# A change to a kernel

A Trainium2 kernel in Tile. Each change is traced through the code before it is run; then its result is given, and at the end why.

## The inputs

From the reference program:

~~~python
D_MODEL = 2048
BATCH = 1
SEQ = 256
DEPTH = 1
ATT_HEADS = 16
ATT_KV_HEADS = 2
HEAD_DIM = 64
ATT_WIDTH = ATT_HEADS * HEAD_DIM
KV_WIDTH = ATT_KV_HEADS * HEAD_DIM
GROUP = ATT_HEADS // ATT_KV_HEADS
WINDOW = 128
BLOCK = 128
ROT_DIM = HEAD_DIM // 4
ROPE_THETA = 500000.0
HG_HEADS = 8
HG_EXPAND = 128
HG_HEAD_V = 128
HG_F_WIDTH = HG_HEADS * HG_EXPAND
HG_V_WIDTH = HG_HEADS * HG_HEAD_V
CHUNK = 64
N_LB = DEPTH + 1
FFN_HIDDEN = ((8 * D_MODEL // 3 + 255) // 256) * 256
N_MOD = 6
IN_COLS = ATT_WIDTH + 2 * KV_WIDTH + 2 * HG_F_WIDTH + 2 * HG_V_WIDTH + 2 * D_MODEL
EPS = 1e-6
DEPTH_2 = 2
N_MIXERS = 2
GRID_W = 64
N_META = 16
NORM_EPS = 1e-6
ATTN_HEADS = 16
ATTN_KV_HEADS = 8
ATTN_GROUP = ATTN_HEADS // ATTN_KV_HEADS
ATTN_HEAD_DIM = 128
ATTN_WIDTH = ATTN_HEADS * ATTN_HEAD_DIM
ATTN_KV_WIDTH = ATTN_KV_HEADS * ATTN_HEAD_DIM
ATTN_IN = 2 * ATTN_WIDTH + 2 * ATTN_KV_WIDTH
Q_BLOCK = 128
ROPE_THETA_2 = 10000.0
ROPE_AXIS_DIM = ATTN_HEAD_DIM // 2
GLA_HEADS = 4
def setup_inputs(seed=0):
    out = dict(first_inputs(seed))
    for name, value in second_inputs(seed + 1).items():
        if name != "x":
            out[name + "_2"] = value
    return out
def setup_inputs(seed=0):
    import zlib
    import numpy as np
    out = dict(_drawn_inputs(seed))
    spreads = {}
    factors = {'hg_lower_bounds': 2.785,
     'attn_q_norm_2': 8.0,
     'attn_k_norm_2': 8.0,
     'gla_o_norm_2': 26.086,
     'post_norm_2': 2.746}
    for name, (base, spread) in spreads.items():
        noise = np.random.default_rng([zlib.crc32(name.encode()), seed]).standard_normal(out[name].shape)
        drawn = base * np.exp(spread * noise) if base else spread * noise
        out[name] = __import__('jax').numpy.asarray(drawn.astype(out[name].dtype))
    for name, factor in factors.items():
        out[name] = (out[name] * factor).astype(out[name].dtype)
    return out
~~~

## The kernel

This version passes the check below. Parts that the changes do not touch are left out, as marked.

~~~python
from contextlib import ExitStack
import concourse.bass as bass
import concourse.tile as tile
from concourse import mybir
from concourse._compat import with_exitstack
F32 = mybir.dt.float32
F32R = mybir.dt.float32r
I32 = mybir.dt.int32
U8 = mybir.dt.uint8
AF = mybir.ActivationFunctionType
ALU = mybir.AluOpType
AX = mybir.AxisListType
PSUM = bass.MemoryType.PSUM
D = 2048
S = 256
META = 16
T2 = S + META
KT = D // 128
# ... lines 19 to 37 stand in the diff
    _n += _w
NVEC = _n
_FCOLS = {}
_n = 0
for _name, _w in [("ident", 128), ("ones", 128), ("perm1", 128), ("perm2", 128), ("cos2", T2),
                  ("sin2", T2), ("invf", 1), ("esel", 15)]:
    _FCOLS[_name] = (_n, _w)
    _n += _w
NFC = _n
NUC = 8 * 128 + 64
def _tile_chunks(ap, nk):
# ... lines 49 to 56 stand in the diff
    for n in range(KT):
        plan += _tile_chunks(a["w_out"][n], KT)
    plan += [a["w_fwave"][k] for k in range(KT)]
    i = 0
    for gi, gn in enumerate(FGROUPS):
# ... lines 62 to 74 left out
def body(ctx, tc, a, out, dbg=None):
    nc = tc.nc
    ctx.enter_context(tc.manual_schedule())
    cst = ctx.enter_context(tc.tile_pool(name="cst", bufs=1))
    wraw = ctx.enter_context(tc.tile_pool(name="wraw", bufs=NRAW))
    whp = ctx.enter_context(tc.tile_pool(name="whp", bufs=NSPLIT))
    wlp = ctx.enter_context(tc.tile_pool(name="wlp", bufs=NSPLIT))
# ... lines 82 to 85 left out
    ps = ctx.enter_context(tc.tile_pool(name="ps", bufs=8, space=PSUM))
    def bank(name):
        return ps.tile([128, 512], F32, tag="b", name=name)
    def slot(name, dt=F32):
        return slp.tile([128, 4 * T2], dt, tag="s", name=name)
    def slot4(name, dt=F32):
        return slot(name, dt)[:, :4 * S].rearrange("p (a t) -> p a t", a=4)
    def tiles(name, n, T, dt=F32):
        sl = {}
        class Lazy:
            def __getitem__(self, i):
# ... lines 97 to 102 stand in the diff
    def t2(name="t2", n=2, T=S):
        return t2p.tile([128, 2 * T2], F32, tag="t", name=name)[:, :n * T].rearrange(
            "p (a t) -> p a t", a=n)
    def small(name, n):
        return sm.tile([128, n], F32, tag=name, name=name)
    tt = nc.vector.tensor_tensor
    stt = nc.vector.scalar_tensor_tensor
    ts = nc.vector.tensor_scalar
    act = nc.scalar.activation
# ... lines 112 to 128 stand in the diff
    def C(name, i=0, n=None):
        o, w = _FCOLS[name]
        n = w - i if n is None else n
        return fc[:, o + i:o + i + n]
    ident = C("ident")
    ones = C("ones")
    identr = cst.tile([128, 128], F32R, name="identr")
# ... lines 136 to 143 stand in the diff
    raws, splits = {}, {}
    ptr = dict(dma=0, hi=0, lo=0, use=0)
    def dma_chunks(upto):
        while ptr["dma"] < min(upto, len(plan)):
            i = ptr["dma"]
            n = plan[i].shape[1]
            raws[i] = wraw.tile([128, CW], F32, tag="raw", name="raw")
            nc.sync.dma_start(out=raws[i][:, :n], in_=plan[i])
            ptr["dma"] += 1
    def split_hi(upto):
        while ptr["hi"] < min(upto, len(plan)):
# ... lines 155 to 157 left out
            wh = whp.tile([128, CW], F32R, tag="wh", name="wh")
# ... lines 159 to 161 left out
    def split_lo(upto):
        while ptr["lo"] < min(upto, len(plan)):
# ... lines 164 to 166 left out
            wl = wlp.tile([128, CW], F32R, tag="wl", name="wl")
# ... lines 168 to 171 left out
    def next_chunk():
        i = ptr["use"]
        ptr["use"] += 1
        split_lo(i + 1)
        split_hi(i + NSPLIT)
        return splits.pop(i)
    def later_chunks():
        i = ptr["use"]
        split_lo(i + NSPLIT - 1)
        dma_chunks(i + NSPLIT + 1)
    def mm3(o, wh, wl, xh, xl, first, last, skip=False):
        kw = dict(skip_group_check=True) if skip else {}
        nc.tensor.matmul(o, lhsT=wh, rhs=xh, start=first, stop=False, **kw)
# ... lines 185 to 192 stand in the diff
        try:
            return next(item[1])
# ... lines 195 to 210 stand in the diff
    def run(nk, hi, lo, T, evac, n):
        acc = bank("acc")
        kc = nk if nk <= 8 else nk // 2
        for k0 in range(0, nk, kc):
            wh, wl = next_chunk()
            for kk in range(kc):
                ks = slice(kk * 128, (kk + 1) * 128)
# ... lines 218 to 220 left out
            budget = kc * T * 3 / 2400.0 - kc * 128 / 960.0 - 0.07
# ... lines 222 to 224 left out
    def rsqrt(v, r, t):
        ts(out=t.bitcast(I32), in0=v.bitcast(I32), scalar1=1, scalar2=None,
           op0=ALU.arith_shift_right)
        ts(out=r.bitcast(I32), in0=t.bitcast(I32), scalar1=-1, scalar2=0x5F3759DF,
           op0=ALU.mult, op1=ALU.add)
        for _ in range(3):
            stt(out=t, in0=r, scalar=-0.5, in1=v, op0=ALU.mult, op1=ALU.mult)
            tt(out=t, in0=t, in1=r, op=ALU.mult)
            stt(out=r, in0=t, scalar=1.5, in1=r, op0=ALU.add, op1=ALU.mult)
# ... lines 234 to 237 left out
        ts(out=v[:, :nf], in0=src[:, :nf], scalar1=1.0 / width, scalar2=1e-6, op0=ALU.mult,
           op1=ALU.add)
# ... lines 240 to 243 left out
    def rstd_rows(acc, T, width):
        bl = blocks(T)
        n = len(bl)
        st = bank("st")
        v, r, w = small("rv", 4), small("rr", 4), small("rw", 4)
        for i, (o, m) in enumerate(bl):
            nc.tensor.matmul(st[:m, i:i + 1], lhsT=acc[:, o:o + m], rhs=ones[:, 0:1], start=True,
                             stop=True)
        if T % 128:
            nc.vector.memset(v, 1.0)
        mean_eps(v, st, T, 1, width)
        rsqrt(v[:, :n], r[:, :n], w[:, :n])
        dg = t2("dg", 3, 128)
        for i, (o, m) in enumerate(bl):
            ts(out=dg[:m, i, :m], in0=ident[:m, :m], scalar1=r[:m, i:i + 1], scalar2=None,
               op0=ALU.mult)
        yield 1.3
        rb = bank("rb")
        for i, (o, m) in enumerate(bl):
            nc.tensor.matmul(rb[:, o:o + m], lhsT=ones[:m, :], rhs=dg[:m, i, :m], start=True,
                             stop=True)
        return rb
    def now(gen):
        while True:
            try:
                next(gen)
            except StopIteration as e:
                return e.value
    def rstd_heads(ss, nh, T, back=True):
# ... lines 273 to 295 left out
    def pair(hi, lo, t, scale=None):
# ... lines 297 to 301 left out
        pair_lo(hi, lo, t, scale)
        yield 0.34
    def pair_lo(hi, lo, t, scale=None):
        if scale is None:
            tt(out=lo, in0=t, in1=hi.bitcast(F32), op=ALU.subtract)
# ... lines 307 to 460 stand in the diff
        ang, trn = t1("ang"), t1("trn")
        posi = t1("posi").bitcast(I32)
        nc.scalar.dma_start(out=posi, in_=a["pos"].partition_broadcast(128))
        yield 0.0
        nc.vector.tensor_copy(ang, posi)
        ts(out=ang, in0=ang, scalar1=C("invf"), scalar2=None, op0=ALU.mult)
        ts(out=trn, in0=ang, scalar1=0.15915494309189535, scalar2=12582912.0, op0=ALU.mult,
           op1=ALU.add)
        ts(out=trn, in0=trn, scalar1=12582912.0, scalar2=None, op0=ALU.subtract)
        yield 0.8
        for part in (6.25, 0.033203125, -1.7817820413520692e-05):
            stt(out=ang, in0=trn, scalar=-part, in1=ang, op0=ALU.mult, op1=ALU.add)
        ts(out=ang, in0=ang, scalar1=3.1415925, scalar2=-3.1415925, op0=ALU.min, op1=ALU.max)
# ... lines 474 to 479 stand in the diff
        run(KT, H1[0], H1[1], S, evac, n)
# ... lines 481 to 486 stand in the diff
            ts(out=Pg[:, i], in0=Pg[:, i], scalar1=lbt[:, 4, n:n + 1], scalar2=lbt[:, 3, n:n + 1],
               op0=ALU.mult, op1=ALU.add)
        key = slot4("key")
        S0 = slot("S0")[:, :1024].rearrange("p (h b t) -> p h b t", h=4, b=2)
# ... lines 491 to 496 left out
        def scores(lhs, rhs):
            out_ = []
            for pr in range(2):
                sb = bank("hgs")
                for i in range(4):
                    hd, b = pr * 2 + i // 2, i % 2
                    sl = slice(b * 128, (b + 1) * 128)
# ... lines 504 to 514 left out
        for lev in range(8):
# ... lines 516 to 537 left out
            if lev:
                tt(out=Rv[:, :, 0, :], in0=Rv[:, :, 0, :], in1=kv[:, :, 0, :], op=ALU.mult)
# ... lines 540 to 545 stand in the diff
                             rhs=Rt[:, i, 128:256], start=True, stop=True)
# ... lines 547 to 553 stand in the diff
                hd = pr * 2 + i
                o = ob[:, i * S:(i + 1) * S]
                vt = vtok[g][:, hd]
                nc.tensor.matmul(o[:, 0:128], lhsT=vt[:, 0], rhs=S0[:, hd, 0], start=True,
                                 stop=True)
                nc.tensor.matmul(o[:, 128:256], lhsT=vt[:, 0], rhs=SX[:, hd], start=True,
                                 stop=False)
# ... lines 561 to 567 stand in the diff
        ss = bank("hgq")
        for i in range(4):
            nc.tensor.matmul(ss[:4, :S], lhsT=C("esel", 7 - i, 4), rhs=sq[:, i], start=(i == 0),
                             stop=(i == 3))
        hr = yield from rstd_heads(ss, 4, S)
        for i in range(4):
            rb = bank("hrb")
            nc.tensor.matmul(rb[:, :S], lhsT=ident[:4, i:i + 1].to_broadcast([4, 128]), rhs=hr,
                             start=True, stop=True)
# ... lines 577 to 582 stand in the diff
            yield 0.0
# ... lines 584 to 615 stand in the diff
        for tb in range(2):
            w = 128 * (tb + 1)
            sc = bank("asc")
            m = maskr[:, 256 - w:].unsqueeze(1).to_broadcast([128, 2, w])
            nc.tensor.matmul(sc[:, :2 * w].rearrange("p (i w) -> p i w", i=2), lhsT=identr, rhs=m,
# ... lines 621 to 634 left out
        ts(out=mx[:, :, :, 2], in0=mx[:, :, :, 1], scalar1=-1.0, scalar2=None, op0=ALU.mult)
# ... lines 636 to 638 left out
        for tb in range(2):
            sv = two("s", tb)
            for i in range(2):
# ... lines 642 to 647 stand in the diff
        yield 0.3
        for tb in range(2):
# ... lines 650 to 653 left out
        for tb in range(2):
            w = 128 * (tb + 1)
            tp = bank("atp")
# ... lines 657 to 677 left out
        for i in range(2):
            pair_lo(oah[jq * 2 + i][p0], oal[jq * 2 + i][p0], ob[p0, i * S:(i + 1) * S])
        att["live"] -= 1
        yield 0.7
    def evac_gh(n, p):
# ... lines 683 to 701 stand in the diff
    gat = tiles("gat", 2 * KT, S)
    def evac_gate(n, p):
        act(out=gat[n], in_=p, func=AF.Tanh, scale=0.5)
    def proj(n):
        y2 = []
        for oph, opl in ((oah, oal), (ohh, ohl)):
            wh, wl = next_chunk()
            yb = bank("yp")
            for k in range(8):
                ks = slice(k * 128, (k + 1) * 128)
# ... lines 712 to 714 left out
            if len(y2) == 1:
                ta = t1()
                stt(out=ta, in0=gat[2 * n], scalar=1.0, in1=y2[0], op0=ALU.add, op1=ALU.mult)
                bg_step(1.0)
            else:
                tb = t1()
                stt(out=tb, in0=gat[2 * n + 1], scalar=1.0, in1=y2[1], op0=ALU.add, op1=ALU.mult)
# ... lines 722 to 734 stand in the diff
    dump("ohh", ohh[3].bitcast(F32))
    dump("mgh", hh[3][:, :S].bitcast(F32))
    def add_sq(acc, sq, n):
# ... lines 738 to 742 left out
    def evac_y(y, acc, T):
        def evac(n, p):
            nc.scalar.copy(y[n], p)
            sq = t1("sq", T)
# ... lines 747 to 752 left out
        tt(out=t, in0=rb[:, :T], in1=y[k], op=ALU.mult)
        stt(out=x[k][:, t0:], in0=t, scalar=col, in1=x[k][:, t0:], op0=ALU.mult, op1=ALU.add)
    def next_layer(y, yacc, Ty, ycol, Tx, xcol, G, T, evac):
        rb = now(rstd_rows(yacc, Ty, D))
        st = bank("xst")
        accs = [bank("wave") for _ in range(G)]
# ... lines 759 to 766 left out
        for k in range(KT):
# ... lines 768 to 770 left out
            wh, wl = next_chunk()
            for g in range(G):
                ks = slice(g * 128, (g + 1) * 128)
# ... lines 774 to 779 left out
        ts(out=v, in0=st[:, :Tx], scalar1=1.0 / D, scalar2=1e-6, op0=ALU.mult, op1=ALU.add)
        rsqrt(v, r2[:, :Tx], w)
        for g in range(G):
            evac(g, accs[g][:, :T])
    finish("pair")
# ... lines 785 to 792 stand in the diff
    ffs = {}
# ... lines 794 to 799 left out
        tt(out=t, in0=p[:, :S], in1=r2[:, :S], op=ALU.mult)
# ... lines 801 to 806 left out
        stt(out=m, in0=t, scalar=cc, in1=m, op0=ALU.add, op1=ALU.mult)
# ... lines 808 to 810 left out
        while j not in ffs:
            yield 0.0
        stt(out=t, in0=t, scalar=cc, in1=ffs.pop(j), op0=ALU.add, op1=ALU.mult)
# ... lines 814 to 827 left out
    def y2_sq(n):
        sq = t1("sq")
# ... lines 830 to 832 left out
    for gi, gn in enumerate(FGROUPS):
        zz["h"], zz["l"] = tiles("zh", gn, S, F32R), tiles("zl", gn, S, F32R)
        n0 = 0
        if gi == 0:
# ... lines 837 to 842 stand in the diff
        finish("ff")
        zh, zl = zz["h"], zz["l"]
        for n in range(KT):
            run(gn, lambda k: zh[k], lambda k: zl[k], S, evac_part(gi), n)
    ada_finish()
    finish("y")
    T = T2
# ... lines 850 to 858 left out
        tt(out=t, in0=p, in1=r2[:, r], op=ALU.mult)
        return t
    def rope2(t, dst):
# ... lines 862 to 864 left out
        tt(out=u, in0=pq[:, :T], in1=C("sin2"), op=ALU.mult)
        tt(out=t, in0=t, in1=C("cos2"), op=ALU.mult)
        tt(out=dst, in0=t, in1=u, op=ALU.add)
    def key_head(n, t):
        sq = t1("sq", T)
        act(out=sq, in_=t, func=AF.Square)
# ... lines 871 to 876 stand in the diff
        rope2(t, kk2[n])
        yield 1.05
# ... lines 879 to 884 stand in the diff
                             start=True, stop=True)
            tt(out=kk2[i], in0=rb[:, :T], in1=kk2[i], op=ALU.mult)
# ... lines 887 to 901 left out
    def query_head(n, t):
        sq = t1("sq", T)
# ... lines 904 to 911 left out
        r = yield from rstd_heads(ss, 1, T, back=False)
# ... lines 913 to 918 stand in the diff
            sc = bank("sc2")
            nc.tensor.matmul(sc[:m, :T], lhsT=q[:, o:o + m], rhs=kk2[j], start=True, stop=True)
            scs.append(sc)
        for b, (o, m) in enumerate(tbs):
# ... lines 923 to 928 left out
        for b, (o, m) in enumerate(tbs):
            pe = t1("pe", T)
# ... lines 931 to 936 stand in the diff
        for b, (o, m) in enumerate(tbs):
            ts(out=pts[b][:m], in0=pts[b][:m], scalar1=mx[:m, b, 3:4], scalar2=None, op0=ALU.mult)
        yield 0.9
        pt = slot("pt")[:, :3 * T].rearrange("p (b t) -> p b t", b=3)
        for sb, (so, sn) in enumerate(tbs):
            tp = bank("tp2")
# ... lines 943 to 967 left out
        stt(out=t, in0=t, scalar=1.0, in1=g, op0=ALU.add, op1=ALU.mult)
        yield 0.35
        while n not in oo:
            yield 0.0
        tt(out=t, in0=t, in1=oo.pop(n), op=ALU.mult)
# ... lines 973 to 1020 left out
        stt(out=fl(N), in0=fl(N), scalar=0.0, in1=fl(E), op0=ALU.min, op1=ALU.subtract)
# ... lines 1022 to 1025 left out
    def gla_scores(hd):
        while hd not in Ns:
# ... lines 1028 to 1046 left out
        tt(out=N[:, 2:4, R], in0=graw, in1=N[:, 2:4, R], op=ALU.subtract)
# ... lines 1048 to 1050 left out
        tt(out=Qi.rearrange("p a (n c) -> p a n c", c=64), in0=Nc,
           in1=Nc[:, :, :, 31:32].to_broadcast([128, 4, 4, 64]), op=ALU.subtract)
        yield 1.1
        act(out=Ki, in_=Qi, func=AF.Exp, scale=-1.0 / 16)
        act(out=Qi, in_=Qi, func=AF.Exp, scale=1.0 / 16)
        yield 0.0
        for d in range(2):
            sl = slice(2 * d, 2 * d + 2)
# ... lines 1059 to 1064 stand in the diff
            blk, hf = ch // 2, ch % 2
            rows = slice(64 * hf, 64 * hf + 64)
            cs = slice(ch * 64, ch * 64 + 64)
            c0 = blk * S + blk * 128 + 64 * hf
# ... lines 1069 to 1075 left out
        for h in (64, 128):
# ... lines 1077 to 1079 left out
            tl = tot[:, :, 0:nb]
            tt(out=tl, in0=gv[:, :, :, 0, h - 1], in1=v[:, 2:4, :, 0, h - 1], op=ALU.subtract)
            tl = tl.unsqueeze(3).to_broadcast([128, 2, nb, h])
# ... lines 1083 to 1117 left out
        tt(out=km, in0=N[:, 0:2, 15:16].to_broadcast([128, 2, 16]), in1=N[:, 0:2, 0:16],
           op=ALU.subtract)
# ... lines 1120 to 1123 left out
        tt(out=km, in0=km, in1=kx[:, :, 0:16], op=ALU.mult)
        tt(out=qm, in0=qm, in1=q, op=ALU.mult)
# ... lines 1126 to 1134 left out
        for hf in range(2):
            rows = slice(64 * hf, 64 * hf + 64)
            for blk in range(2):
                c0 = blk * 128 + 64 * hf
# ... lines 1139 to 1144 stand in the diff
            vbs[hd] = (slot("vAB")[:, :1024].rearrange("p (a d) -> p a d", a=2),
                       t2("vM", 4, 128)[:16].rearrange("p a t -> p (a t)"))
        vb, vM = vbs[hd]
        cs = slice(n * 128, (n + 1) * 128)
# ... lines 1149 to 1155 left out
    def gla_out(hd):
        while hd not in SSs:
# ... lines 1158 to 1160 left out
        acc = t1("oacc")
# ... lines 1162 to 1172 left out
        rb = yield from rstd_rows(acc, S, 512)
# ... lines 1174 to 1179 left out
        tt(out=lr, in0=p, in1=r2, op=ALU.mult)
# ... lines 1181 to 1211 left out
        stt(out=t, in0=t, scalar=1.0, in1=g, op0=ALU.add, op1=ALU.mult)
# ... lines 1213 to 1215 left out
        tt(out=t, in0=t, in1=gouts[n // 4][:, n % 4], op=ALU.mult)
# ... lines 1217 to 1237 left out
    rb = now(rstd_rows(yacc, S, D))
# ... lines 1239 to 1241 left out
def _pack(np, w, cols):
    K = w.shape[0]
    kt = K // 128
    v = w.reshape(kt, 128, w.shape[1])
    out = np.zeros((len(cols), 128, kt, 128), w.dtype)
    for i, c in enumerate(cols):
        for dst, src, n in c:
            out[i, :, :, dst:dst + n] = v[:, :, src:src + n].transpose(1, 0, 2)
    return out.reshape(len(cols), 128, kt * 128)
# ... lines 1251 to 1255 left out
    return [[(0, start + i * 128, 128)] for i in range(n)]
def _layout(inp):
# ... lines 1258 to 1279 stand in the diff
    wf = f["w_ffn_in"][0]
    cols = [t for p in zip(_full(0, 44), _full(HID, 44)) for t in p]
    a["w_fwave"] = _wave(np, wf, cols[:GF])
    a["w_ffn_in"] = _pack(np, wf, cols[GF:])
    k0 = 0
# ... lines 1285 to 1287 left out
    cols = _full(2048, 8) + _full(3072, 8)
# ... lines 1289 to 1296 left out
    cols = [[(0, 6144, 16), (32, 6160, 16)]]
    for h in range(5):
        if h < 4:
            cols += _full(h * 256, 2) + _full(1024 + h * 256, 2) + _full(2048 + h * 512, 4)
        if h >= 1:
            cols += _full(4096 + (h - 1) * 512, 4)
    a["gla_wave"] = _wave(np, f["gla_w_in_2"][0], cols[:G2])
    a["gla_w_in"] = _pack(np, f["gla_w_in_2"][0], cols[G2:])
# ... lines 1305 to 1311 stand in the diff
                 qn=col(f["attn_q_norm_2"][0]), kn=col(f["attn_k_norm_2"][0]),
                 gkb=col(f["gla_gk_bias_2"][0]), gon=col(f["gla_o_norm_2"][0]),
                 sink=np.broadcast_to(f["attn_sinks"][0], (128, 16)))
    a["vec"] = np.concatenate([parts[n] for n in _VCOLS], axis=1)
# ... lines 1316 to 1351 left out
        same = (sidx // (2 * h)) == (tidx // (2 * h))
# ... lines 1353 to 1371 left out
~~~

## The check

Each version is built for the chip and then run in the instruction-level simulator with its race detector on. The run must end, and the outputs must be finite and agree with the reference within bounds. A version can fail by a data race, a semaphore race, a deadlock, NaN or inf, wrong values, a read of memory that it has not written, or a refusal by the build. The simulator fills memory that was never written with NaN and refuses most reads of bytes that still belong to an earlier tile. Tile gives a tile its slot at its first write; tiles of one tag take their slots in the order in which the code first writes them, while other ready work may be reordered; a deadlock over slots is found when the kernel is built.

## Change 1, to the kernel above

~~~diff
--- before.py
+++ after.py
@@ -19,19 +19,21 @@
 HID = 5632
 FGROUPS = [16, 16, 12]
 CW = 1024
-NWAVE = 14
+KG = [2, 2, 4, 4, 4]
+G1 = 28
 GF = 6
 G2 = 6
 TF = S + 2
 LAG2 = 2
-NSLOT = 18
+NSLOT = 22
 NT1 = 13
 NT2 = 4
 NRAW = 5
+NHOLD = 5
 NSPLIT = 3
 _VCOLS = {}
 _n = 0
-for _name, _w in [("bada", 96), ("gpm", 16), ("gqm", 16), ("gpf", 16), ("gqf", 16),
+for _name, _w in [("c", 16), ("bada", 96), ("gpm", 16), ("gqm", 16), ("gpf", 16), ("gqf", 16),
                   ("hglb", 16), ("hgn", 1), ("pre", 32), ("post", 32), ("qn", 1), ("kn", 1),
                   ("gkb", 16), ("gon", 4), ("sink", 16)]:
     _VCOLS[_name] = (_n, _w)
@@ -49,8 +51,8 @@
     kc = nk if nk <= 8 else nk // 2
     return [ap[:, k0 * 128:(k0 + kc) * 128] for k0 in range(0, nk, kc)]
 def _plan(a):
-    plan = [a["w_wave"][k, h] for k in range(KT) for h in range(2)]
-    for i in range(60):
+    plan = [a["w_first"][i] for i in range(a["w_first"].shape[0])]
+    for i in range(74 - G1):
         plan += _tile_chunks(a["w_in"][i], KT)
     for n in range(KT):
         plan += _tile_chunks(a["w_proj"][n], KT)
@@ -97,6 +99,9 @@
                 if i // 4 not in sl:
                     sl[i // 4] = slot(f"{name}{i // 4}", dt)
                 return sl[i // 4][:, (i % 4) * T:(i % 4 + 1) * T]
+            def two(self, i):
+                return sl[i // 4][:, (i % 4) * T:(i % 4 + 2) * T].rearrange(
+                    "p (a t) -> p a t", a=2)
         return Lazy()
     def t1(name="t1", T=S):
         return t1p.tile([128, T2], F32, tag="t", name=name)[:, :T]
@@ -112,17 +117,17 @@
     def dump(name, ap):
         if dbg and name in dbg:
             nc.sync.dma_start(out=dbg[name], in_=ap)
-    cb = [slot("cb")[:, :CW] for _ in range(2)]
-    for i in range(2):
-        nc.sync.dma_start(out=cb[i], in_=a["c"][i * CW:(i + 1) * CW].partition_broadcast(128))
     vec = cst.tile([128, NVEC], F32, name="vec")
     fc = cst.tile([128, NFC], F32, name="fc")
     uc = cst.tile([128, NUC], U8, name="uc")
     nc.scalar.dma_start(out=vec, in_=a["vec"])
-    x = [cst.tile([128, T2], F32, name=f"x{k}") for k in range(KT)]
-    for k in range(KT):
-        nc.scalar.dma_start(out=x[k], in_=a["xt"][k])
     nc.scalar.dma_start(out=fc, in_=a["fc"])
+    def load_x():
+        xs = [slot("x") for _ in range(KT // 4)]
+        for i, t in enumerate(xs):
+            nc.sync.dma_start(out=t, in_=a["xt"][i])
+        return [xs[k // 4][:, (k % 4) * T2:(k % 4 + 1) * T2] for k in range(KT)]
+    x = load_x()
     def V(name, i=0, n=1):
         o, w = _VCOLS[name]
         return vec[:, o + i:o + i + n]
@@ -136,8 +141,7 @@
     maskr = cst.tile([128, 2 * 128], F32R, name="maskr")
     hh = [cst.tile([128, T2], F32R, name=f"hh{k}") for k in range(KT)]
     hl = [cst.tile([128, T2], F32R, name=f"hl{k}") for k in range(KT)]
-    mod2 = cst.tile([128, 96, 2], F32, name="mod2")
-    mod = cst.tile([128, 6, KT], F32, name="mod")
+    mod = cst.tile([128, 6 * KT], F32, name="mod")
     gcol = cst.tile([128, 4, KT], F32, name="gcol")
     r2 = cst.tile([128, T2], F32, name="r2")
     plan = _plan(a)
@@ -185,8 +189,7 @@
         nc.tensor.matmul(o, lhsT=wh, rhs=xl, start=False, stop=False, **kw)
         nc.tensor.matmul(o, lhsT=wl, rhs=xh, start=False, stop=last, **kw)
     bg = []
-    st_ = dict(credit=0.0, quota=0.0, rate=0.55)
-    ada_todo = []
+    st_ = dict(credit=0.0, quota=0.0, rate=0.0)
     def spawn(gen, name=None):
         bg.append((name, gen))
     def advance(item):
@@ -195,16 +198,27 @@
         except StopIteration:
             bg.remove(item)
             return 0.0
-    def bg_step(budget, width=5):
+    def bg_step(budget, width=14):
         st_["credit"] = min(st_["credit"] + budget, 2.5)
         for item in list(bg)[:width]:
             if st_["credit"] <= 0:
                 break
             st_["credit"] -= advance(item)
         st_["quota"] = min(st_["quota"] + st_["rate"], 4.0)
-        if st_["quota"] >= 1.0 and (st_["credit"] > 0.0 or st_["quota"] >= 2.0):
+        if st_["quota"] >= 1.0:
             st_["quota"] -= 1.0
-            st_["credit"] -= ada_step()
+            ada_step()
+    done = set()
+    def until(*keys):
+        while any(k not in done for k in keys):
+            yield 0.0
+    held = dict(n=0, most=NHOLD)
+    def acquire(n):
+        while held["n"] + n > held["most"]:
+            yield 0.0
+        held["n"] += n
+    def release(n):
+        held["n"] -= n
     def finish(*names):
         while any(n in names for n, _ in bg):
             bg_step(2.0, 8)
@@ -307,154 +321,150 @@
         else:
             stt(out=lo, in0=t, scalar=scale, in1=hi.bitcast(F32), op0=ALU.mult, op1=ALU.subtract)
     ada_raw = []
-    ada_done = []
-    def ada_load(take):
-        if not ada_todo:
-            return
-        s, j, half = ada_todo.pop(0)
-        raw = take()
-        nc.sync.dma_start(out=raw, in_=a["w_ada"][s * KT + j, :, half * CW:(half + 1) * CW])
-        ada_raw.append((s, j, half, raw))
+    ada_todo = []
+    def modv(s, j, n=1):
+        return mod[:, s * KT + j:s * KT + j + n]
+    def unit_first(j0, g):
+        def view(t):
+            return t[:, :2 * KT].rearrange("p (s j) -> p s j", s=2)[:, :, j0:j0 + g].rearrange(
+                "p s (b q) -> p s b q", b=2)
+        return dict(w=g * 64, view=view, tv="p (q s b r) -> p s b q r", td=dict(s=2, b=2, r=32),
+                    src=lambda k: a["w_ada"][k][:, 0:2, j0 * 128:(j0 + g) * 128],
+                    raw=lambda t: t[:, :g * 256].rearrange("p (s d) -> p s d", s=2),
+                    cols=[(0, "gpm", 1, j0, g, 1.0)])
+    def unit_half(s, h):
+        def view(t):
+            o = s * KT + h * 8
+            return t[:, o:o + 8].rearrange("p (i q) -> p i q", i=4)
+        g = {2: (1, "gqm", 0.0), 4: (2, "gpf", 1.0), 5: (3, "gqf", 0.0)}.get(s)
+        return dict(w=256, view=view, tv="p (q i r) -> p i q r", td=dict(i=4, r=32),
+                    src=lambda k: a["w_ada"][k][:, s, h * 1024:(h + 1) * 1024],
+                    raw=lambda t: t,
+                    cols=[(g[0], g[1], s, h * 8, 8, g[2])] if g else [])
     def ada_take():
         return wraw.tile([128, CW], F32, tag="raw", name="araw")
+    def ada_load(take=ada_take):
+        if ada_todo:
+            u, k = ada_todo.pop(0)
+            raw = take()
+            nc.sync.dma_start(out=u["raw"](raw), in_=u["src"](k))
+            ada_raw.append((u, k, raw))
     def ada_use():
-        s, j, half, raw = ada_raw.pop(0)
-        i = s * KT + j
-        stt(out=raw, in0=raw, scalar=1.0, in1=cb[half], op0=ALU.mult, op1=ALU.mult,
-            accum_out=mod2[:, i, half:half + 1])
-        if half == 0:
-            return
-        m = mod[:, s, j:j + 1]
-        stt(out=m, in0=mod2[:, i, 0:1], scalar=mod2[:, i, 1:2], in1=V("bada", i), op0=ALU.add,
-            op1=ALU.add)
-        g = {1: (0, "gpm"), 2: (1, "gqm"), 4: (2, "gpf"), 5: (3, "gqf")}.get(s)
-        if g is not None:
-            stt(out=gcol[:, g[0], j:j + 1], in0=m, scalar=0.0 if s in (2, 5) else 1.0,
-                in1=V(g[1], j), op0=ALU.add, op1=ALU.mult)
+        u, k, raw = ada_raw.pop(0)
+        w = u["w"]
+        if k == 0:
+            u["bank"] = bank("ada")
+        for i in range(4):
+            nc.tensor.matmul(u["bank"][32 * i:32 * i + 32, :w],
+                             lhsT=V("c", k).to_broadcast([128, 32]),
+                             rhs=raw[:, i * w:(i + 1) * w], start=(k == 0), stop=(k == KT - 1),
+                             skip_group_check=True)
+        return u if k == KT - 1 else None
+    def ada_columns(u):
+        w = u["w"]
+        row = t1("row")
+        nc.scalar.copy(row[:, :w], u["bank"][:, :w])
+        yield 0.0
+        tp = bank("adat")
+        for q in range(w // 128):
+            qs = slice(q * 128, (q + 1) * 128)
+            nc.tensor.transpose(tp[:, qs], row[:, qs], ident)
+        tv = tp[:, :w].rearrange(u["tv"], **u["td"])
+        tv = tv[:, :, :, :, 0] if len(u["td"]) == 3 else tv[:, :, :, 0]
+        bada = vec[:, _VCOLS["bada"][0]:_VCOLS["bada"][0] + 96]
+        tt(out=u["view"](mod), in0=tv, in1=u["view"](bada), op=ALU.add)
+        for gi, name, s, j0, n, one in u["cols"]:
+            stt(out=gcol[:, gi, j0:j0 + n], in0=modv(s, j0, n), scalar=one, in1=V(name, j0, n),
+                op0=ALU.add, op1=ALU.mult)
+        yield 0.3
     def ada_step():
-        if not ada_raw:
-            ada_load(ada_take)
-            return 0.0
-        ada_use()
-        ada_load(ada_take)
-        return 1.3
+        if ada_raw:
+            u = ada_use()
+            if u:
+                spawn(ada_columns(u), "ada")
+        ada_load()
     def ada_finish(left=0):
         while len(ada_todo) + len(ada_raw) > left:
             ada_step()
+        finish("ada")
     def shift_columns():
         for j in range(KT):
-            nc.scalar.copy(hh[j][:, S:TF], mod[:, 3, j:j + 1].to_broadcast([128, 2]))
+            nc.scalar.copy(hh[j][:, S:TF], modv(3, j).to_broadcast([128, 2]))
         yield 0.0
         for j in range(KT):
-            tt(out=hl[j][:, S:TF], in0=mod[:, 3, j:j + 1].to_broadcast([128, 2]),
+            tt(out=hl[j][:, S:TF], in0=modv(3, j).to_broadcast([128, 2]),
                in1=hh[j][:, S:TF].bitcast(F32), op=ALU.subtract)
             if j % 4 == 3:
                 yield 0.3
     R = slice(META, T2)
     P = [slot4(f"P{g}") for g in range(2)]
     qh = [slot4(f"qh{g}") for g in range(2)]
-    vtok = [slot(f"vtok{g}")[:, :1024].rearrange("p (h b d) -> p h b d", h=4, b=2)
-            for g in range(2)]
-    def evac_f(n, p):
-        act(out=P[n // 4][:, n % 4], in_=p, func=AF.Sigmoid)
-    def evac_q(n, p):
-        t, q = t1(), qh[n // 4][:, n % 4]
-        act(out=t, in_=p, func=AF.Tanh, scale=0.5)
-        nc.scalar.copy(q, p)
-        spawn(silu2(q, t), "silu")
-    def silu2(q, t):
-        stt(out=q, in0=t, scalar=1.0, in1=q, op0=ALU.add, op1=ALU.mult)
-        yield 0.34
-    def to_tokens(t, dst):
+    ih = [slot4(f"ih{g}") for g in range(2)]
+    vtok = [None, None]
+    qr = tiles("qr", 8, S)
+    def to_tokens(t, dst, key=None):
         vt = bank("vt")
         for b in range(2):
             nc.tensor.transpose(vt[:, b * 128:(b + 1) * 128], t[:, b * 128:(b + 1) * 128], ident)
         nc.scalar.copy(dst, vt[:, :256].rearrange("p (b d) -> p b d", b=2))
-        yield 0.0
-    def evac_i(n, p):
-        t = t1()
-        nc.scalar.copy(t, p)
-        spawn(to_tokens(t, vtok[n // 4][:, n % 4]), "tok")
-    ssq = t1("ssq")
-    for k in range(KT):
-        sq = t1()
-        act(out=sq, in_=x[k][:, R], func=AF.Square)
-        if k == 0:
-            nc.vector.tensor_copy(ssq, sq)
-        else:
-            tt(out=ssq, in0=ssq, in1=sq, op=ALU.add)
-    rb = now(rstd_rows(ssq, S, D))
-    rbs = t1("rbs")
-    nc.scalar.copy(rbs, rb[:, :S])
-    accs = [bank("wave") for _ in range(NWAVE // 2)]
-    wacc = [accs[n // 2][:, (n % 2) * S:(n % 2 + 1) * S] for n in range(NWAVE)]
-    ada_todo += [(s, j, h) for j in range(KT) for s in (1, 0) for h in range(2)]
-    take = lambda: slot("araw")[:, :CW]
-    for _ in range(4):
-        ada_load(take)
-    dma_chunks(2)
-    for _ in range(4):
-        ada_load(take)
-    hfs = {}
-    def first_h(k):
-        for _ in range(4):
-            ada_use()
-        hf = hfs[k] = t1("hf")
-        ts(out=hf, in0=xns.pop(k), scalar1=gcol[:, 0, k:k + 1], scalar2=mod[:, 0, k:k + 1],
-           op0=ALU.mult, op1=ALU.add)
-        nc.scalar.copy(hh[k][:, :S], hf)
-    def first_x(k):
-        xns[k] = t1("xn")
-        nc.gpsimd.tensor_tensor(out=xns[k], in0=x[k][:, R], in1=rbs, op=ALU.mult)
-    xns = {}
-    first_x(0)
-    first_h(0)
-    for k in range(KT):
-        if k + 1 < KT:
-            first_x(k + 1)
-        pair_lo(hh[k][:, :S], hl[k][:, :S], hfs.pop(k))
-        for half in range(2):
-            wh, wl = next_chunk()
-            nw = NWAVE // 2
-            for i in range(nw):
-                n = half * nw + i
-                ks = slice(i * 128, (i + 1) * 128)
-                mm3(wacc[n], wh[:, ks], wl[:, ks], hh[k][:, :S], hl[k][:, :S],
-                    k == 0 and n % 2 == 0, k == KT - 1, skip=True)
-            dma_chunks(ptr["use"] + 2)
-            for _ in range(2):
-                ada_load(take)
-        if k + 1 < KT:
-            first_h(k + 1)
-    for n in range(NWAVE):
-        kind, i = (evac_f, evac_q, evac_i)[n // 4] if n < 12 else evac_f, n % 4
-        kind(i if n < 12 else 4 + i, wacc[n])
-    ada_todo += [(s, j, h) for s in (2, 3, 4, 5) for j in range(KT) for h in range(2)]
-    for i in range(0, NUC, 256):
-        n = min(256, NUC - i)
+        done.add(key)
+        yield 0.0
+    def first_place(n):
+        if n >= 24:
+            n -= 24
+            return pair_of(qr, n), aq_pair(n)
+        g, i = n // 12, n % 4
+        kind = n % 12 // 4
+        t = (P, qh, ih)[kind][g][:, i:i + 2]
+        return t, (f_pair, q_pair, i_pair)[kind](g, i, t)
+    def pair_of(tl, n):
+        tl[n]
+        return tl.two(n)
+    def f_pair(g, i, t):
+        act(out=t, in_=t, func=AF.Sigmoid)
+        done.add(("f", g, i))
+        yield 0.0
+    def q_pair(g, i, t):
+        th = t2("th")
+        act(out=th, in_=t, func=AF.Tanh, scale=0.5)
+        yield 0.0
+        stt(out=t, in0=th, scalar=1.0, in1=t, op0=ALU.add, op1=ALU.mult)
+        done.add(("q", g, i))
+        yield 0.6
+    def i_pair(g, i, t):
+        if i == 0:
+            vtok[g] = slot(f"vtok{g}")[:, :1024].rearrange("p (h b d) -> p h b d", h=4, b=2)
+        yield from to_tokens(t[:, 0], vtok[g][:, i], None)
+        yield from to_tokens(t[:, 1], vtok[g][:, i + 1], ("i", g, i))
+    def aq_pair(n):
+        yield from rope1(n, qr[n], qr[n])
+        yield from rope1(n + 1, qr[n + 1], qr[n + 1])
+    hgn2 = cst.tile([128, 1], F32, name="hgn2")
+    gon2 = cst.tile([128, 4], F32, name="gon2")
+    hpi = cst.tile([128, 1], F32, name="hpi")
+    lbt = cst.tile([128, 5, 8], F32, name="lbt")
+    def later_constants():
+        for i in range(0, NUC, 256):
+            n = min(256, NUC - i)
+            t = t1("mask")
+            nc.scalar.dma_start(out=t[:, :n], in_=a["uc"][:, i:i + n])
+            nc.gpsimd.tensor_copy(uc[:, i:i + n], t[:, :n])
         t = t1("mask")
-        nc.scalar.dma_start(out=t[:, :n], in_=a["uc"][:, i:i + n])
-        nc.gpsimd.tensor_copy(uc[:, i:i + n], t[:, :n])
-    t = t1("mask")
-    nc.scalar.dma_start(out=t, in_=a["amask"])
-    nc.scalar.copy(maskr, t)
-    nc.scalar.copy(identr, ident)
-    hgn2 = cst.tile([128, 1], F32, name="hgn2")
-    ts(out=hgn2, in0=V("hgn"), scalar1=0.5, scalar2=None, op0=ALU.mult)
-    gon2 = cst.tile([128, 4], F32, name="gon2")
-    ts(out=gon2, in0=V("gon", 0, 4), scalar1=0.5, scalar2=None, op0=ALU.mult)
-    hpi = cst.tile([128, 1], F32, name="hpi")
-    nc.vector.memset(hpi, 1.5707963267948966)
-    lbt = cst.tile([128, 5, 8], F32, name="lbt")
-    a0, a1 = V("hglb", 0, 8), V("hglb", 8, 8)
-    tt(out=lbt[:, 0], in0=a0, in1=a1, op=ALU.max)
-    tt(out=lbt[:, 1], in0=a0, in1=lbt[:, 0], op=ALU.subtract)
-    tt(out=lbt[:, 2], in0=a1, in1=lbt[:, 0], op=ALU.subtract)
-    act(out=lbt[:, 1:3], in_=lbt[:, 1:3], func=AF.Exp)
-    tt(out=lbt[:, 3], in0=lbt[:, 1], in1=lbt[:, 2], op=ALU.add)
-    nc.vector.reciprocal(out=lbt[:, 3], in_=lbt[:, 3])
-    tt(out=lbt[:, 3], in0=lbt[:, 3], in1=lbt[:, 1], op=ALU.mult)
-    ts(out=lbt[:, 4], in0=lbt[:, 3], scalar1=-1.0, scalar2=1.0, op0=ALU.mult, op1=ALU.add)
+        nc.scalar.dma_start(out=t, in_=a["amask"])
+        nc.scalar.copy(maskr, t)
+        nc.scalar.copy(identr, ident)
+        ts(out=hgn2, in0=V("hgn"), scalar1=0.5, scalar2=None, op0=ALU.mult)
+        ts(out=gon2, in0=V("gon", 0, 4), scalar1=0.5, scalar2=None, op0=ALU.mult)
+        nc.vector.memset(hpi, 1.5707963267948966)
+        a0, a1 = V("hglb", 0, 8), V("hglb", 8, 8)
+        tt(out=lbt[:, 0], in0=a0, in1=a1, op=ALU.max)
+        tt(out=lbt[:, 1], in0=a0, in1=lbt[:, 0], op=ALU.subtract)
+        tt(out=lbt[:, 2], in0=a1, in1=lbt[:, 0], op=ALU.subtract)
+        act(out=lbt[:, 1:3], in_=lbt[:, 1:3], func=AF.Exp)
+        tt(out=lbt[:, 3], in0=lbt[:, 1], in1=lbt[:, 2], op=ALU.add)
+        nc.vector.reciprocal(out=lbt[:, 3], in_=lbt[:, 3])
+        tt(out=lbt[:, 3], in0=lbt[:, 3], in1=lbt[:, 1], op=ALU.mult)
+        ts(out=lbt[:, 4], in0=lbt[:, 3], scalar1=-1.0, scalar2=1.0, op0=ALU.mult, op1=ALU.add)
     akv = slot4("akv")
     kr, vat, cos1, sin1 = (akv[:, i] for i in range(4))
     def angles():
@@ -474,6 +484,7 @@
         stt(out=trn, in0=ang, scalar=-1.0, in1=ang, op0=ALU.mult, op1=ALU.max)
         act(out=sin1, in_=ang, func=AF.Sin)
         act(out=cos1, in_=trn, func=AF.Sin, scale=-1.0, bias=hpi)
+        done.add("angles")
         yield 1.6
     H1 = (lambda k: hh[k][:, :S]), (lambda k: hl[k][:, :S])
     def win(evac, n):
@@ -481,6 +492,10 @@
     ohh, ohl = tiles("ohh", 8, S, F32R), tiles("ohl", 8, S, F32R)
     oah, oal = tiles("oah", 8, S, F32R), tiles("oal", 8, S, F32R)
     def hgrn(g):
+        if g:
+            yield from until(("hgrn", g - 1))
+        yield from until(*[(kind, g, i) for kind in "fqi" for i in (0, 2)])
+        yield from acquire(2)
         Pg, q = P[g], qh[g]
         for i in range(4):
             n = g * 4 + i
@@ -540,6 +555,7 @@
             if lev < 7:
                 tt(out=Pv[:, :, 1, :], in0=Pv[:, :, 1, :], in1=last, op=ALU.add)
             yield 1.8
+        release(2)
         sb = bank("hgx")
         for i in range(4):
             nc.tensor.matmul(sb[:, i * 128:(i + 1) * 128], lhsT=Rt[:, i, 0:128],
@@ -547,7 +563,7 @@
         SX = key.rearrange("p a t -> p (a t)")[:, :512].rearrange("p (h t) -> p h t", h=4)
         nc.scalar.copy(SX, sb.rearrange("p (h t) -> p h t", h=4))
         yield 0.0
-        o_ = slot4("oh")
+        o_ = Pg
         for pr in range(2):
             ob = bank("oh")
             for i in range(2):
@@ -561,7 +577,7 @@
                 nc.tensor.matmul(o[:, 128:256], lhsT=vt[:, 1], rhs=S0[:, hd, 1], start=False,
                                  stop=True)
             nc.scalar.mul(o_[:, pr * 2:pr * 2 + 2], ob.rearrange("p (h t) -> p h t", h=2), 0.5)
-        sq = slot4("osq")
+        sq = slot4("R")
         act(out=sq, in_=o_, func=AF.Square)
         dump(f"oh{g}", o_)
         yield 0.0
@@ -577,6 +593,7 @@
             tt(out=o_[:, i], in0=rb[:, :S], in1=o_[:, i], op=ALU.mult)
             yield 0.34
         ohs[g] = o_
+        done.add(("hgrn", g))
     ohs = {}
     def hg_gate(hd, t):
         while hd // 4 not in ohs:
@@ -584,32 +601,35 @@
         stt(out=t, in0=t, scalar=1.0, in1=ohs[hd // 4][:, hd % 4], op0=ALU.add, op1=ALU.mult)
         yield 0.34
         yield from pair(ohh[hd], ohl[hd], t, hgn2)
-    qr = tiles("qr", 8, S)
-    def rope1(t, dst):
+    def rope1(n, t, dst):
+        yield from until("angles")
         pq = bank("pq")
         nc.tensor.matmul(pq[:, :S], lhsT=C("perm1"), rhs=t, start=True, stop=True)
         u = t1()
         tt(out=u, in0=pq[:, :S], in1=sin1, op=ALU.mult)
         tt(out=t, in0=t, in1=cos1, op=ALU.mult)
         tt(out=dst, in0=t, in1=u, op=ALU.add)
+        done.add(("rope", n))
         yield 1.0
     def evac_rope1(n, p):
         t = t1()
         nc.scalar.copy(t, p)
-        spawn(rope1(t, qr[n] if n < 8 else kr), "rope")
+        spawn(rope1(n, t, qr[n] if n < 8 else kr), "rope")
     def evac_av(n, p):
         t = t1()
         nc.scalar.copy(t, p)
-        spawn(to_tokens(t, vat.rearrange("p (b d) -> p b d", b=2)), "rope")
+        spawn(to_tokens(t, vat.rearrange("p (b d) -> p b d", b=2), "vat"), "rope")
     att = dict(live=0)
     def two(name, tb):
         if tb:
             return t2(name, 2, 256)
         return t1(name).rearrange("p (a t) -> p a t", a=2)
     def attend1(g, jq):
+        yield from until("vat", ("rope", 8), ("rope", 2 * jq), ("rope", 2 * jq + 1))
         while att["live"] >= 2:
             yield 0.0
         att["live"] += 1
+        yield from acquire(2)
         p0 = slice(64 * g, 64 * g + 64)
         sk = V("sink", g * 8 + jq * 2, 2)
         scs = []
@@ -642,6 +662,7 @@
                 act(out=sv[:, i], in_=scs[tb][:, i], func=AF.Exp, scale=0.125,
                     bias=mx[:, tb, i, 2:3], accum_out=mx[:, tb, i, 4:5])
             pr.append(sv)
+        release(2)
         yield 0.0
         tt(out=mx[:, :, :, 4], in0=mx[:, :, :, 4], in1=mx[:, :, :, 3], op=ALU.add)
         nc.vector.reciprocal(out=mx[:, :, :, 5], in_=mx[:, :, :, 4])
@@ -683,19 +704,98 @@
         t = t1("gh")
         act(out=t, in_=p, func=AF.Tanh, scale=0.5)
         spawn(hg_gate(n, t), "hg")
-    for n in (6, 7):
-        win(evac_f, n)
-    spawn(hgrn(0), "hg")
-    spawn(angles(), "ang")
-    for n in range(4, 8):
-        win(evac_q, n)
-    for n in range(4, 8):
-        win(evac_i, n)
+    st = bank("st")
+    for k in range(KT):
+        sq = t1()
+        act(out=sq, in_=x[k][:, R], func=AF.Square)
+        nc.tensor.matmul(st[:, :S], lhsT=ones, rhs=sq, start=(k == 0), stop=(k == KT - 1))
+    rbs, v, w = t1("rbs"), t1("rv"), t1("rw")
+    ts(out=v, in0=st[:, :S], scalar1=1.0 / D, scalar2=1e-6, op0=ALU.mult, op1=ALU.add)
+    rsqrt(v, rbs, w)
+    units = [unit_first(sum(KG[:i]), g) for i, g in enumerate(KG)]
+    ada_todo += [(u, k) for u in units for k in range(KT)]
+    take = lambda: slot("araw")[:, :CW]
+    def first_h(k):
+        hf = hfs[k] = t1("hf")
+        stt(out=hf, in0=x[k][:, R], scalar=gcol[:, 0, k:k + 1], in1=rbs, op0=ALU.mult,
+            op1=ALU.mult)
+        act(out=hh[k][:, :S], in_=hf, func=AF.Identity, bias=modv(0, k))
+    def first_lo(k):
+        stt(out=hl[k][:, :S], in0=hfs.pop(k), scalar=modv(0, k), in1=hh[k][:, :S].bitcast(F32),
+            op0=ALU.add, op1=ALU.subtract)
+    hfs = {}
+    for _ in range(6):
+        ada_load(take)
+    for k in range(KT):
+        u = ada_use()
+        if k < KT - 6:
+            ada_load(take)
+        else:
+            dma_chunks(min(k - KT + 7, 4))
+    now(ada_columns(u))
+    for _ in range(4):
+        ada_load(take)
+    for k in range(KG[0]):
+        first_h(k)
+    for k in range(KG[0]):
+        first_lo(k)
+    k0 = 0
+    for gi, g in enumerate(KG):
+        m = 8 // g
+        nch = G1 // m
+        steps, fin = 0, None
+        last = gi == len(KG) - 1
+        for c in range(nch):
+            wh, wl = next_chunk()
+            banks = []
+            for i in range(m):
+                if i % 2 == 0:
+                    banks.append(bank("acc"))
+                o = banks[-1][:, i % 2 * S:(i % 2 + 1) * S]
+                for kk in range(g):
+                    ks = slice((i * g + kk) * 128, (i * g + kk + 1) * 128)
+                    mm3(o, wh[:, ks], wl[:, ks], hh[k0 + kk][:, :S], hl[k0 + kk][:, :S],
+                        kk == 0 and i % 2 == 0, kk == g - 1, skip=True)
+            if c == nch - 2 and not last:
+                next(fin)
+                for k in range(k0 + g, k0 + g + KG[gi + 1]):
+                    first_h(k)
+            if c == nch - 1 and not last:
+                for k in range(k0 + g, k0 + g + KG[gi + 1]):
+                    first_lo(k)
+            later_chunks()
+            for i, p in enumerate(banks):
+                dst, then = first_place(c * m + i * 2)
+                p = p.rearrange("p (a t) -> p a t", a=2)
+                if gi == 0:
+                    nc.scalar.copy(dst, p)
+                else:
+                    tt(out=dst, in0=p, in1=dst, op=ALU.add)
+                if last:
+                    spawn(then, "first")
+            while not last and steps < min(KT, -(-KT * (c + 1) // (nch - 2))):
+                u = ada_use()
+                ada_load(take)
+                steps += 1
+                if u:
+                    fin = ada_columns(u)
+                    next(fin)
+            if last:
+                bg_step(0.8)
+                if c == 0:
+                    spawn(angles(), "ang")
+                if c == 6:
+                    spawn(hgrn(0), "hg")
+            if gi == 2 and c == 0:
+                later_constants()
+        k0 += g
+    units = [unit_half(s, h) for s in (2, 4, 3) for h in range(2)]
+    ada_todo += [(u, k) for u in units for k in range(KT)]
+    st_["rate"] = 0.65
     spawn(hgrn(1), "hg")
-    for n in range(9):
+    for n in range(G1 - 24, 9):
         win(evac_rope1, n)
     win(evac_av, 0)
-    finish("rope")
     for g in range(2):
         for jq in range(4):
             spawn(attend1(g, jq), "att")
@@ -722,13 +822,16 @@
                 tt(out=ta, in0=ta, in1=tb, op=ALU.add)
                 spawn(pair(H1[0](n), H1[1](n), ta, 0.5), "pair")
                 bg_step(0.7)
-    for n in range(24):
+    for n in range(28):
         win(evac_gate, n)
     for n in range(8):
+        while n // 4 not in ohs:
+            bg_step(2.0)
         win(evac_gh, n)
-    for n in range(24, 32):
+    for n in range(28, 32):
         win(evac_gate, n)
-    finish("hg", "att")
+    finish("hg", "att", "rope")
+    x[:] = load_x()
     for n in range(KT):
         proj(n)
     dump("oah", oah[3].bitcast(F32))
@@ -785,8 +888,7 @@
     y, yacc = tiles("y", KT, S), t1("yacc")
     for n in range(KT):
         run(KT, H1[0], H1[1], S, evac_y(y, yacc, S), n)
-    ada_finish(2 * KT)
-    st_["rate"] = 0.1
+    ada_finish()
     spawn(shift_columns(), "y")
     finish("y")
     ffc = cst.tile([128, 88], F32, name="ffc")
@@ -837,6 +939,9 @@
             next_layer(y, yacc, S, lambda k: gcol[:, 1, k:k + 1], S,
                        lambda k: gcol[:, 2, k:k + 1], GF, TF, evac_ff)
             dump("x1", x[5])
+            units = [unit_half(5, h) for h in range(2)]
+            ada_todo += [(u, k) for u in units for k in range(KT)]
+            st_["rate"] = 0.2
             n0 = GF
         for n in range(n0, 2 * gn):
             run(KT, H2[0], H2[1], TF, evac_ff, n)
@@ -871,6 +976,7 @@
         nc.scalar.mul(t, t, V("kn"))
         yield 0.0
         if n == 0:
+            yield from acquire(1)
             ssb["k"] = bank("kss")
         nc.tensor.matmul(ssb["k"][:8, :T], lhsT=C("esel", 7 - n, 8), rhs=sq, start=(n == 0),
                          stop=(n == 7))
@@ -879,6 +985,7 @@
         if n < 7:
             return
         kr_ = yield from rstd_heads(ssb["k"], 8, T)
+        release(1)
         for i in range(8):
             rb = bank("krb")
             nc.tensor.matmul(rb[:, :T], lhsT=ident[:8, i:i + 1].to_broadcast([8, 128]), rhs=kr_,
@@ -913,6 +1020,7 @@
         rq = small("rq", 3)
         ts(out=rq, in0=r[:, :3], scalar1=SC2, scalar2=None, op0=ALU.mult)
         j, i = n // 2, n % 2
+        yield from acquire(3)
         scs = []
         mx = small("mx2", 12).rearrange("p (b c) -> p b c", b=3)
         for b, (o, m) in enumerate(tbs):
@@ -931,6 +1039,7 @@
             act(out=pe[:m], in_=scs[b][:m, :T], func=AF.Exp, scale=rq[:m, b:b + 1],
                 bias=mx[:m, b, 1:2], accum_out=mx[:m, b, 2:3])
             pts.append(pe)
+        release(3)
         yield 0.0
         for b, (o, m) in enumerate(tbs):
             nc.vector.reciprocal(out=mx[:m, b, 3:4], in_=mx[:m, b, 2:3])
@@ -1059,6 +1168,7 @@
             tt(out=Qi[:, sl], in0=Qi[:, sl], in1=q, op=ALU.mult)
             tt(out=Ki[:, sl], in0=Ki[:, sl], in1=kx[:, :, R], op=ALU.mult)
             yield 1.2
+        yield from acquire(2)
         main = bank("gm")
         bk = bank("gb")
         for ch in range(4):
@@ -1139,6 +1249,7 @@
                 nc.vector.copy_predicated(SS[rows, blk, c0:c0 + 64],
                                           uc[rows, 1024:1088], bk[rows, blk * 64:blk * 64 + 64])
         SSs[hd] = SS
+        release(2)
         yield 0.6
     def gla_value(hd, n, t):
         if n == 0:
@@ -1258,22 +1369,27 @@
     import numpy as np
     f = {k: np.asarray(v) for k, v in inp.items()}
     a = {}
-    a["xt"] = np.concatenate([f["meta_tokens_2"], f["x"][0]], axis=0).T.reshape(KT, 128, T2)
+    a["xt"] = np.concatenate([f["meta_tokens_2"], f["x"][0]], axis=0).T.reshape(
+        KT // 4, 4, 128, T2).transpose(0, 2, 1, 3).reshape(KT // 4, 128, 4 * T2)
     a["pos"] = f["positions"][0]
-    a["c"] = f["c"][0]
-    a["w_ada"] = f["w_ada"][0].T.reshape(96, 128, D)
+    a["w_ada"] = f["w_ada"][0].reshape(KT, 128, 6, D)
     w = f["w_in"][0]
     qa = [[(0, j * 64, 64), (64, (j + 8) * 64, 64)] for j in range(8)]
     ka, va = _full(1024, 1), _full(1152, 1)
     q_h, f_h, i_h, g_h = (_full(1280 + i * 1024, 8) for i in range(4))
     ga, gb = _full(5376, 16), _full(5376 + D, 16)
     gab = [t for p in zip(ga, gb) for t in p]
-    order = (f_h[:4] + q_h[:4] + i_h[:4] + f_h[4:] + q_h[4:] + i_h[4:] + qa + ka + va + gab[:24]
-             + g_h + gab[24:])
-    nw = NWAVE // 2
-    a["w_wave"] = _pack(np, w, order[:NWAVE]).reshape(2, nw, 128, KT, 128).transpose(
-        3, 0, 2, 1, 4).reshape(KT, 2, 128, nw * 128)
-    a["w_in"] = _pack(np, w, order[NWAVE:])
+    order = (f_h[:4] + q_h[:4] + i_h[:4] + f_h[4:] + q_h[4:] + i_h[4:] + qa + ka + va + gab[:28]
+             + g_h + gab[28:])
+    first = _pack(np, w, order[:G1])
+    parts, k0 = [], 0
+    for g in KG:
+        m = 8 // g
+        parts.append(first[:, :, k0 * 128:(k0 + g) * 128].reshape(
+            G1 // m, m, 128, g * 128).transpose(0, 2, 1, 3).reshape(G1 // m, 128, CW))
+        k0 += g
+    a["w_first"] = np.concatenate(parts, axis=0)
+    a["w_in"] = _pack(np, w, order[G1:])
     wp = f["w_attn_proj"][0].reshape(2, 8, 64, D).transpose(1, 0, 2, 3).reshape(1024, D)
     a["w_proj"] = _pack(np, np.concatenate([wp, f["w_hgrn_proj"][0]], axis=0), _full(0, 16))
     a["w_out"] = _pack(np, f["w_out"][0], _full(0, 16))
@@ -1305,7 +1421,7 @@
     a["gla_w_out"] = _pack(np, f["gla_w_out_2"][0], _full(0, 16))
     a["gk_up"] = f["gla_gk_up_2"][0]
     col = lambda t: np.asarray(t).reshape(-1, 128).T
-    parts = dict(bada=col(f["b_ada"][0]), gpm=col(f["g_pre_mix"][0]),
+    parts = dict(c=col(f["c"][0]), bada=col(f["b_ada"][0]), gpm=col(f["g_pre_mix"][0]),
                  gqm=col(f["g_post_mix"][0]), gpf=col(f["g_pre_ffn"][0]),
                  gqf=col(f["g_post_ffn"][0]), hglb=col(f["hg_lower_bounds"]),
                  hgn=col(f["hg_norm"][0]), pre=col(f["pre_norm_2"]), post=col(f["post_norm_2"]),
~~~

### Trace

1. Hunks, in order.
 - Constants: `KG`, `G1 = 28`, NSLOT 18→22, `NHOLD`, a 16-column "c" vector.
 - `_plan`: `w_first`, then `74 - G1` w_in tiles.
 - `Lazy.two`; `x` moves from cst to four slots; `mod2` and `cb` go; `mod` is flat.
 - `bg_step` width 14; `until`, `acquire`, `release`.
 - Modulation on TensorE (`ada_use`, `ada_columns`).
 - First projections by k group, summed in SBUF (`first_place`, the `f/q/i/aq` pairs).
 - `hgrn`, `rope1`, `attend1`, keys, queries and GLA wait on `done` or on held banks.
 - `o_ = Pg`; x reload before `proj`; step-5 units moved into the FFN; host layouts.

2. Space. A slot is 4*272*4 = 4352 B, so four more add 17408. Sixteen `x` tiles of 1088 free 17408, `mod2` frees 768, and vec grows by 64. The net is 704 B less.

3. Modulation operands. For g=2, w=128 and the raw tile holds 4*128 = 512 = g*256 columns. For g=4, w=256 and it holds 1024. `unit_half` has w=256 and 1024 columns. The DMA shapes [128,2,g*128] and [128,1024] agree on both sides. Host `w_ada` reshaped to (16,128,6,2048) puts input row k*128+p on partition p, matching `V("c", k)`.

4. Do four `start` matmuls in one bank clear each other? Outputs sit on partitions 32i to 32i+31. The Trainium skill's PSUM page makes the zero region one bank times the quadrants written, so i=0..3 are separate. The same page lets different column tiles use one bank at once. Stationary is [128,32] fp32, moving [128,w], and starts 0/32/64/96 are legal. Each quadrant keeps its own sum over k=0..15.

5. Are the columns read back correctly? After transposing, `tp[p, q*128+32i+r]` holds column i*w+q*128+p. For `unit_half`, j = 2i+q, and the view `(i q)` with i=4 agrees. For `unit_first`, i = 2s+b and 2w = g*128, so j = b*g/2+q, matching `(b q)` with b=2. With g=2, q is 1 and `tp[:, :128]` splits as 1*2*2*32. Length-3 `td` takes the five-index branch. The gcol entries keep 1.0 for s=1,4 and 0.0 for s=2,5. The mapping is exact.

6. Are mod and gcol written before the first group? Six loads, then k=0..9 load ten more, giving 16 for unit 0. At k=15 `ada_use` returns u and `now(ada_columns(u))` runs to the end. `first_h(0)` and `first_h(1)` follow.

7. Later groups. gi=0: nch=7, limits ceil(16(c+1)/5) = 4,7,10,13,16, so u returns at c=4 and `next(fin)` does the PSUM copy. At c=5 = nch-2, `next(fin)` runs through the gcol write, then `first_h(2)`, `first_h(3)`; the low parts come at c=6. gi=2: nch=14, limit 16 at c=11, columns at c=12. gi=3 consumes units[4], the last. No group's `fin` is None when used.

8. Weights. `w_first` has 7+7+14+14+14 = 56 chunks. Each is m*g*128 = 1024 wide with block i*g+kk, which is the `ks` used. `w_in` has 46 tiles; the calls take n=4..8 (5), av (1), 28 gates, 8 gh, 4 gates = 46. The host order `gab[:28] + g_h + gab[28:]` matches.

9. Accumulation flags: for i odd, `first` is False. The even half's start cleared the whole bank, so the odd half's first write overwrites and later ones add. m=2 gives one bank, m=4 two. gi=0 copies into dst, so the `tt` of gi>0 reads written bytes. n=0, 12, 26 map to P0[0:2], P1[0:2], qr[2:4]. `two(2)` takes columns 512 to 1023 of a 1088-column slot.

10. Low parts: hh is round(hf+mod), and hl is (hf+mod)-hh with the same per-partition scalar. Both follow the old form. The halves written belong to k indices not being multiplied.

11. Can a wait key never appear? `hgrn` wants ("f","q","i", g, 0/2). `f_pair` and `q_pair` add i=0,2; `i_pair` passes ("i",g,i) on its second transpose. vtok[g] is made by i=0, which stands earlier in the list than i=2. `angles` adds its key, and `hpi` was set in gi=2. `attend1` needs "vat" and rope 0..8: 0..3 come from `aq_pair`, 4..8 from `evac_rope1`. The later `finish` omits "first", but `attend1` depends on those rope keys and `hgrn` on the rest.

12. Held banks, limit 5. hgrn takes 2 once and each attend 2 once, so 2+2 runs and a third waits; no holder asks again in printed lines. Key heads take 1 with held at 0 at that point, queries 3, GLA 2. With one acc and one modulation bank, 5+2 = 7 of 8 leaves one transient. Post-release banks such as `ob` in `attend1` can add to this across yields; lines 657 to 677 are left out, so the exact peak cannot be formed.

13. `next_layer` keeps rb, st and six waves: eight banks. Would an ada bank be a ninth? `ada_finish()` empties everything before it, and the step-5 units are queued only after it. A second `ada_finish()` precedes layer two.

14. Slots. First phase: x 4, P/qh/ih 6, qr 1, araw 6 = 17. While hgrn(1) runs: P0, P1, qh1, vtok1, about four temporaries, qr 2, akv 1, oah/oal up to 4, gates up to 7, near 22. hgrn stands first in bg and costs up to 1.8 against about 1.4 per step, so attends likely run mostly after it, when its temporaries are gone. At the x reload: oh 4, oa 4, gat 8, x 4 = 20. FFN: x takes back the four added slots.

15. Raw tiles: the first units use slots; later there is one ada tile beside about two waiting chunks, within five. The reloaded x has the same host layout [4,128,4*T2], and before the reload nothing changed x.

16. `o_ = Pg`: the write comes after the level loop, and the printed output matmuls read vt, S0 and SX. Tile orders the in-place write behind earlier readers.

17. Forecast. Layouts, flags, keys and counts close. The riskiest new access is the four-quadrant start matmul, closed by `u["bank"][32 * i:32 * i + 32, :w]`. The remaining doubt is a peak of banks or slots in steps 12 and 14 that printed lines do not total; no failure was shown.

Verdict before the run: it passes the check (chance of passing: 73 in 100).

### Result

The version passed the check.

## Why change 1 passed

A near version deadlocked:

~~~text
DeadlockException: Deadlock detected!
Tile xst_9428 (needed by I-9468, InstMatmult from kernel.py::879) is waiting for a slot of tag 'b' of pool 'ps' (bufs=8); all of that tag's slots are held by ada_9099, rb_9425, wave_9429, wave_9430, wave_9431, wave_9432, wave_9433, wave_9434.
Tile raw_9599 (needed by I-9600, InstDMACopy from kernel.py::155) is waiting for a slot of tag 'raw' (without tag= or offset=, a tile's tag is its name) of pool 'wraw' (bufs=5); all of that tag's slots are held by araw_9392, raw_9471, raw_9503, raw_9535, raw_9567.
[cut]
~~~

From that version to this one:

~~~diff
--- before.py
+++ after.py
@@ -790,5 +790,5 @@
                 later_constants()
         k0 += g
-    units = [unit_half(s, h) for s in (2, 4, 3, 5) for h in range(2)]
+    units = [unit_half(s, h) for s in (2, 4, 3) for h in range(2)]
     ada_todo += [(u, k) for u in units for k in range(KT)]
     st_["rate"] = 0.65
@@ -889,6 +889,5 @@
     for n in range(KT):
         run(KT, H1[0], H1[1], S, evac_y(y, yacc, S), n)
-    ada_finish(2 * KT)
-    st_["rate"] = 0.1
+    ada_finish()
     spawn(shift_columns(), "y")
     finish("y")
@@ -941,4 +940,7 @@
                        lambda k: gcol[:, 2, k:k + 1], GF, TF, evac_ff)
             dump("x1", x[5])
+            units = [unit_half(5, h) for h in range(2)]
+            ada_todo += [(u, k) for u in units for k in range(KT)]
+            st_["rate"] = 0.2
             n0 = GF
         for n in range(n0, 2 * gn):
~~~

The tightest place is `next_layer`. It holds `rb`, `st = bank("xst")` and `accs = [bank("wave") for _ in range(G)]`, and G is `GF = 6`. That makes 1+1+6 = 8 banks, the whole of pool `ps` (`bufs=8`).

A modulation unit opens its bank at `if k == 0` and keeps it until its sixteenth chunk has been multiplied and `ada_columns` has copied the row out. A half-done unit is therefore a ninth holder.

In the near version `ada_finish(2 * KT)` lets 32 chunks remain, as many as the two units of step 5 have. Likely an `ada_step` reached k=0. The message shows the rest: `xst_9428` waits while `ada_9099`, `rb_9425` and six `wave` tiles hold all eight banks. The raw tile wait in the same message fits as a consequence, with chunks queued behind matmuls that cannot run.

Here the argumentless `ada_finish()` runs before `next_layer` and drains every unit, `finish("ada")` included. The step-5 units are added only after `next_layer` returns, and the second `ada_finish()` ends them before the second layer. The rule comes from the message and from the bank count in the code: in a phase that takes all eight banks, such as `next_layer`, every slot of tag `b` must be obtainable before its holders can finish.

The trace in hindsight. Step 13 decided it: it counted eight banks and placed both drains on the right side. At least one step is false. Step 14 says "araw 6 = 17", but six raw slots are in flight only before `P` is written. The loop over `KG` starts after four loads and takes one for one, so the sum is 4+6+1+4 = 15. The other counts checked hold: 704 B, 56 chunks, 46 tiles. Steps 12 and 14 left bank and slot peaks open, partly on left-out lines and with rough estimates. The pass settles that the build finds no deadlock over them, but not their exact peaks. Step 4's four quadrant starts gave right values in the simulator; on a chip they are not run.

To carry over. When background work gains a PSUM bank held across many steps, count it against every phase that takes all eight banks, and check that it is drained before that phase and queued again only afterwards.
